# A change to a kernel

A Trainium2 kernel in raw Bass. Each change is traced through the code before it is run; then its result is given, and at the end why.

## The inputs

From the reference program:

~~~python
D_MODEL = 2048
BATCH = 1
SEQ = 256
DEPTH = 1
HEAD_DIM = 128
MIX_WIDTH = D_MODEL
N_HEADS = MIX_WIDTH // HEAD_DIM
N_HEADS_MOBA = N_HEADS // 2
N_HEADS_DIL = N_HEADS - N_HEADS_MOBA
W_MOBA = N_HEADS_MOBA * HEAD_DIM
W_DIL = N_HEADS_DIL * HEAD_DIM
QKV_SPLITS = (W_MOBA, 2 * W_MOBA, 3 * W_MOBA, 3 * W_MOBA + W_DIL, 3 * W_MOBA + 2 * W_DIL)
ROT_DIM = HEAD_DIM // 4
ROPE_THETA = 500000.0
MOBA_BLOCK = 256
MOBA_TOPK = 3
MOBA_QCHUNK = 32
DIL_PAIRS = ((128, 1), (512, 4), (2048, 16))
DIL_BLOCK = 128
D_FF = 4 * D_MODEL
CONV_WIDTH = 3
RMS_EPS = 1e-6
SCALE = HEAD_DIM ** -0.5
NEG = -1e30
kernel_name = 'hymba_moba_dilated_convffn_block'
_drawn_inputs = setup_inputs
def setup_inputs(seed: int = 0) -> dict:
    key = jax.random.key(seed)
    ks = jax.random.split(key, 14)
    f32 = jnp.float32
    def nrm(k, shape, scale):
        return jax.random.normal(k, shape, f32) * scale
    def gain(k, n):
        return 1.0 + 0.02 * jax.random.normal(k, (DEPTH, n), f32)
    return {
        'x': jax.random.normal(ks[0], (BATCH, SEQ, D_MODEL), f32),
        'positions': jnp.broadcast_to(jnp.arange(SEQ, dtype=jnp.int32), (BATCH, SEQ)),
        'attn_pre_g': gain(ks[1], D_MODEL),
        'w_qkv': nrm(ks[2], (DEPTH, D_MODEL, 3 * MIX_WIDTH), D_MODEL ** -0.5),
        'moba_out_g': gain(ks[3], W_MOBA),
        'dil_out_g': gain(ks[4], W_DIL),
        'w_o': nrm(ks[5], (DEPTH, MIX_WIDTH, D_MODEL), MIX_WIDTH ** -0.5),
        'attn_post_g': gain(ks[6], D_MODEL),
        'ffn_pre_g': gain(ks[7], D_MODEL),
        'w_gate': nrm(ks[8], (DEPTH, D_MODEL, D_FF), D_MODEL ** -0.5),
        'w_up': nrm(ks[9], (DEPTH, D_MODEL, D_FF), D_MODEL ** -0.5),
        'conv_w': nrm(ks[10], (DEPTH, CONV_WIDTH, D_FF), CONV_WIDTH ** -0.5),
        'conv_b': nrm(ks[11], (DEPTH, D_FF), 0.01),
        'w_down': nrm(ks[12], (DEPTH, D_FF, D_MODEL), D_FF ** -0.5),
        'ffn_post_g': gain(ks[13], D_MODEL),
    }
def setup_inputs(seed=0):
    import zlib
    import numpy as np
    out = dict(_drawn_inputs(seed))
    spreads = {}
    factors = {'moba_out_g': 17.632,
     'dil_out_g': 16.813,
     'attn_post_g': 3.406,
     'ffn_pre_g': 3.417,
     'conv_b': 24.02,
     'ffn_post_g': 16.659}
    for name, (base, spread) in spreads.items():
        noise = np.random.default_rng([zlib.crc32(name.encode()), seed]).standard_normal(out[name].shape)
        drawn = base * np.exp(spread * noise) if base else spread * noise
        out[name] = __import__('jax').numpy.asarray(drawn.astype(out[name].dtype))
    for name, factor in factors.items():
        out[name] = (out[name] * factor).astype(out[name].dtype)
    return out
~~~

## The kernel

This version passes the check below. Parts that the changes do not touch are left out, as marked.

~~~python
from contextlib import ExitStack
import concourse.bass as bass
from concourse import mybir
ALU = mybir.AluOpType
ACT = mybir.ActivationFunctionType
AX_X = mybir.AxisListType.X
F32 = mybir.dt.float32
F32R = mybir.dt.float32r
I32 = mybir.dt.int32
P = 128
SEQ = 256
D = 2048
DFF = 4 * D
DH = 128
HEADS = D // DH
GROUP_HEADS = HEADS // 2
GROUP_W = GROUP_HEADS * DH
TT = SEQ // P
KT = D // P
FT = DFF // P
CHUNK = 512
CT = CHUNK // P
QUADS = HEADS // CT
CHUNKS_PER_GROUP = GROUP_W // CHUNK
UNIT = 1024
RING = 4
CHUNK_UNITS = KT // 2
QUAD_UNITS = 3 * CHUNK_UNITS
OUT_CHUNKS = D // CHUNK
O_START = QUADS * QUAD_UNITS
O_UNITS = OUT_CHUNKS * CHUNK_UNITS
F_START = O_START + O_UNITS
F_ITERS = DFF // CHUNK
F_UNITS = 2 * CHUNK_UNITS
D_START = F_START + F_ITERS * F_UNITS
D_UNITS = 8
D_ITERS = FT // 4
KEYS = 3 * P
SCALE = float(DH) ** -0.5
EPS = 1e-6
ROT = DH // 4
NEG = -1e30
TWO_PI_PARTS = (6.28125, 2029 / 2.0 ** 20, 3.019915981956753e-07)
ROUND_MAGIC = 12582912.0
PI = 3.1415925
def wait_from(eng, sem, value):
    if not isinstance(value, int) or value > 0:
        eng.wait_ge(sem, value)
class Chain:
    def __init__(self, eng, sem):
        self.eng, self.sem, self.base, self.n = eng, sem, 0, 0
    def link(self, ins):
        ins.then_inc(self.sem, 1)
        self.n += 1
    def settle(self):
        self.eng.wait_ge(self.sem, self.base + self.n)
    def mark(self):
        return self.n
    def enter(self, i, first, per_step):
        self.entry = self.base + self.n
        self.base = (i - first) * per_step + self.entry
        self.per_step, self.n = per_step, 0
    def leave(self, steps):
        assert self.n == self.per_step, (self.n, self.per_step)
        self.base, self.n = self.entry + steps * self.per_step, 0
def layer_kernel(nc, x, positions, attn_pre_g, w_qkv, moba_dil_g, w_o, attn_post_g, ffn_pre_g,
                 w_gate, w_up, conv, w_down, ffn_post_g, identity, score_mask, key_count,
                 rope_cols, out):
    with ExitStack() as ctx:
        def sb(name, shape, dt=F32):
            return ctx.enter_context(nc.sbuf_tensor(name, shape, dt))
        def sem(name):
            return ctx.enter_context(nc.semaphore(name))
# ... lines 74 to 80 left out
        ones = sb("ones", [P, P])
# ... lines 82 to 91 left out
        group_bc = sb("group_bc", [P, SEQ])
        minus_half = sb("minus_half", [P, TT])
        sumsq = sb("sumsq", [P, TT])
        var = sb("var", [P, TT])
# ... lines 96 to 102 left out
        KIB = 1024
        ARENA = 81 * KIB
        arena = sb("arena", [P, ARENA // 4])
        arena_at = nc.sbuf_base - ARENA
        plan = {"at": 0}
        def place(name, shape, dt=F32, at=None):
            if at is not None:
                plan["at"] = at
            size = 4
            for n in shape[1:]:
                size *= n
            t = nc.alloc_sbuf_tensor_at(name, shape, dt, offset=arena_at + plan["at"])
            plan["at"] += size
            assert plan["at"] <= ARENA, (name, plan["at"])
            return t
        mixT_hi = place("mixT_hi", [P, KT, SEQ], F32R, at=0)
        mixT_lo = place("mixT_lo", [P, KT, SEQ], F32R)
# ... lines 120 to 122 left out
        V = place("V", [P, TT, CHUNK])
        masked = place("masked", [P, KEYS])
        exps = place("exps", [P, KEYS])
        probs = place("probs", [P, KEYS])
        pT = place("pT", [P, KEYS])
        o_sq = place("o_sq", [P, SEQ])
        shuffled = [place(f"shuffled{s}", [ROT, SEQ]) for s in range(2)]
        mask_t = place("mask_t", [P, 2, KEYS])
        count_t = place("count_t", [P, 2, KEYS])
        row_max = sb("row_max", [P, TT])
# ... lines 133 to 149 left out
        psum = ctx.enter_context(nc.psum_tensor("psum", [P, 8 * CHUNK], F32))
        bank = [psum[:, b * CHUNK:(b + 1) * CHUNK] for b in range(8)]
        Q_BANK, K_BANK, V_BANK, S_BANK, O_BANK = 0, 2, 4, 6, 7
        GATE_BANKS, UP_BANKS = (0, 1, 4, 5), (2, 3, 6, 7)
        SSQ_COL = KEYS
# ... lines 155 to 168 left out
        s_var = sem("var_ready")
# ... lines 170 to 172 left out
        s_bc_copied = sem("broadcast_copied")
# ... lines 174 to 185 left out
        s_exp = sem("exps_ready")
        s_prob = sem("probs_ready")
        s_pT = sem("probs_transposed")
        s_pT_out = sem("pT_evacuated")
        s_pv = sem("pv_done")
        s_o_out = sem("o_evacuated")
        s_ssq = sem("head_sumsq_done")
        s_ssq_read = sem("head_sumsq_read")
        s_mix = sem("mix_ready")
        s_mix_hi = sem("mix_hi_ready")
        s_mix_lo = sem("mix_lo_ready")
# ... lines 197 to 212 left out
        s_store = sem("result_stored")
        s_dve = sem("dve_steps")
        s_pool = sem("pool_steps")
        o_units = ([(c, kp) for c in range(3) for kp in range(CHUNK_UNITS // 2)]
                   + [(c, kp) for c in range(3) for kp in range(CHUNK_UNITS // 2, CHUNK_UNITS)]
                   + [(3, kp) for kp in range(CHUNK_UNITS)])
        o_last = {c: max(m for m, (cc, _) in enumerate(o_units) if cc == c) for c in range(OUT_CHUNKS)}
        ATTEND_AT = (0, 4, 8, 12)
        ATTEND_TAIL = (0, 3, 6, 9)
        TAIL_UNITS = 12
        TAIL_END = TAIL_UNITS + RING - 1
        def q_done(i):
            return i * QUAD_UNITS + CHUNK_UNITS
        def k_done(i):
            return i * QUAD_UNITS + 2 * CHUNK_UNITS
        def v_done(i):
            return i * QUAD_UNITS + 3 * CHUNK_UNITS
        def y_done(c):
            return O_START + o_last[c] + 1
        def gate_done(i):
            return i * F_UNITS + (F_START + CHUNK_UNITS)
        def up_done(i):
            return i * F_UNITS + (F_START + F_UNITS)
        DOWN_DONE = D_START + D_ITERS * D_UNITS
# ... lines 237 to 245 left out
        def _(sp):
            def load(rnd, s, src, parts):
                wait_from(sp, s_lo, 4 * rnd + s - 3)
                dst = stage[s][:, :].rearrange("p (a n) -> p a n", a=parts)
                sp.dma_start(dst, src).then_inc(s_stage[s], 16)
# ... lines 251 to 254 left out
            def load_quad(i):
                for part in range(3):
                    col = (i // CHUNKS_PER_GROUP) * (3 * GROUP_W) + part * GROUP_W \
                        + (i % CHUNKS_PER_GROUP) * CHUNK
                    for kp in range(CHUNK_UNITS):
                        n = part * CHUNK_UNITS + kp
                        load(i * (QUAD_UNITS // RING) + n // RING, n % RING,
                             qkv_rows[:, 2 * kp:2 * kp + 2, bass.ds(col, CHUNK)], 2)
            def load_constants():
                sp.dma_start(cols[:, KT:2 * KT], ffn_pre_g).then_inc(s_const, 16)
                sp.dma_start(cols[:, 2 * KT:3 * KT], moba_dil_g).then_inc(s_const, 16)
                sp.dma_start(conv_c[:, :, :], conv).then_inc(s_const, 16)
                sp.dma_start(mask_t[:, :, :], score_mask.rearrange("g p k -> p g k")).then_inc(s_const, 16)
                sp.dma_start(count_t[:, :, :], key_count.rearrange("g p k -> p g k")).then_inc(s_const, 16)
                sp.dma_start(post_g[:, :], attn_post_g.to_broadcast((P, D))).then_inc(s_gain, 16)
                sp.dma_start(ffn_g[:, :], ffn_post_g.to_broadcast((P, D))).then_inc(s_gain, 16)
# ... lines 271 to 288 left out
            for t in range(TT):
                for c in (0, 2):
                    sp.wait_ge(s_res, t * OUT_CHUNKS + c + 1)
                    sp.dma_start(out_rows[:, t, c * CHUNK:(c + 1) * CHUNK],
                                 y_out[:, t, c * CHUNK:(c + 1) * CHUNK]).then_inc(s_store, 16)
            sp.wait_ge(s_store, 16 * OUT_CHUNKS * TT)
        @block.scalar
        def _(act):
# ... lines 297 to 300 left out
            def high_part(rnd, s):
                act.wait_ge(s_stage[s], 16 * (rnd + 1))
                wait_from(act, s_used, 4 * rnd + s - 3)
                nc.scalar.copy(w_hi[s][:, :], stage[s][:, :]).then_inc(s_hi, 1)
            def residual_high(b, done, gain):
                act.wait_ge(s_xT, done + b + 1)
                for kk in range(2):
                    k = 2 * b + kk
                    nc.scalar.activation(hT_hi[:, k, :], bank[UP_BANKS[b % 4]][:, kk * SEQ:(kk + 1) * SEQ],
                                         ACT.Copy, scale=cols[:, gain + k:gain + k + 1]).then_inc(s_hT_hi, 1)
            def residual_sumsq(t):
                nc.scalar.activation(trash[:, t, :], resid[:, t, :], ACT.Square,
                                     accum_out=sumsq[:, t:t + 1]).then_inc(s_sumsq, 1)
            def attend(i, n, at):
                for h in range(CT):
                    g = i * CT + (h - CT)
                    if n == at[h] + 4:
                        act.wait_ge(s_max, g + 1)
                        for t, (a, b) in enumerate(((0, P), (P, KEYS))):
                            nc.scalar.activation(exps[:, a:b], masked[:, a:b], ACT.Exp, scale=SCALE,
                                                 bias=neg_max[:, t:t + 1]).then_inc(s_exp, 1)
                    if n == at[h] + 6:
                        act.wait_ge(s_pT, g + 1)
                        nc.scalar.copy(pT[:, :], bank[O_BANK][:, 0:KEYS]).then_inc(s_pT_out, 1)
                    if n == at[h] + 7:
                        act.wait_ge(s_pv, g + 1)
                        nc.scalar.copy(oT[:, bass.ds(g, 1), :],
                                       bank[O_BANK][:, 0:SEQ]).then_inc(s_o_out, 1)
                        nc.scalar.activation(o_sq[:, :], bank[O_BANK][:, 0:SEQ],
                                             ACT.Square).then_inc(s_o_out, 1)
            def v_rows(i):
                act.wait_ge(s_used, v_done(i))
                for t in range(TT):
                    nc.scalar.activation(V[:, t, :], bank[V_BANK + t][:, :], ACT.Copy,
                                         scale=rms_row[:, t:t + 1]).then_inc(s_v_out, 1)
            def mix_high(half):
                act.wait_ge(s_mix, (half + 1) * CT)
                nc.scalar.copy(mixT_hi[:, half * CT:(half + 1) * CT, :],
                               oT[:, half * CT:(half + 1) * CT, :]).then_inc(s_mix_hi, 1)
# ... lines 340 to 366 left out
            def y_squares(c, t, b, signal):
                wait_from(act, signal, c * TT + t)
                nc.scalar.activation(chunk_trash[:, :], bank[b][:, :], ACT.Square,
                                     accum_out=y_sumsq[:, t, c:c + 1]).then_inc(signal, 1)
            for m in range(O_UNITS):
                high_part((O_START + m) // RING, m % RING)
                if m == 3:
                    v_rows(QUADS - 1)
                attend(QUADS, m, ATTEND_TAIL)
                if m == TAIL_END:
                    attend(QUADS, m + 1, ATTEND_TAIL)
                    mix_high(2)
                    mix_high(3)
                for c in range(OUT_CHUNKS - 1):
                    if m == min(o_last[c] + 4, O_UNITS - 1):
                        act.wait_ge(s_used, y_done(c))
                        for t in range(TT):
                            y_squares(c, t, 2 * c + t, s_y_sq)
            def high_parts_ahead(n0, n1):
                for n in range(n0, n1):
                    high_part((F_START + n) // RING, n % RING)
# ... lines 388 to 392 left out
            def gate_cross_out(i, n):
                j = n - 11
                if not 0 <= j < CT:
                    return
                act.wait_ge(s_used, gate_done(i))
                if not (isinstance(i, int) and i == 0 and j < 2):
                    act.wait_ge(s_gate_out, i * CT + (j - 1))
                nc.scalar.copy(gate_cross[j % 2][:, :],
                               bank[GATE_BANKS[j]][:, SEQ:2 * SEQ]).then_inc(s_gate_cross, 1)
            def up_cross_out(i, n):
                j = n - 3
                if not 0 <= j < CT:
                    return
                act.wait_ge(s_used, up_done(i))
                if not (isinstance(i, int) and i == 0 and j < 2):
                    act.wait_ge(s_up_sum, i * CT + (j - 1))
                nc.scalar.copy(up_cross[j % 2][:, :],
                               bank[UP_BANKS[j]][:, SEQ:2 * SEQ]).then_inc(s_up_cross, 1)
            def ffn_gelu(i, n):
                j = n - 12
                if not 0 <= j < CT:
                    return
                wait_from(act, s_up_out, i * CT)
                act.wait_ge(s_conv, i * CT + j + 1)
                nc.scalar.activation(act_g[:, j, :], conv_acc[j % 2][:, :],
                                     ACT.Gelu_apprx_tanh).then_inc(s_gelu, 1)
# ... lines 419 to 430 left out
            def ffn(i):
                for n in range(F_UNITS):
                    high_part(i * (F_UNITS // RING) + F_START // RING + n // RING, n % RING)
                    up_cross_out(i - 1, n)
                    gate_cross_out(i, n)
                    ffn_gelu(i, n)
# ... lines 437 to 457 left out
            def down_squares(t, half):
                b = (t * OUT_CHUNKS + 2 * half) * CHUNK
                nc.scalar.activation(square_out[:, 2 * t + half, :], psum[:, b:b + UNIT], ACT.Square,
                                     accum_out=y_sumsq[:, t, half:half + 1]).then_inc(s_d_sq, 1)
# ... lines 462 to 470 left out
            for t in range(TT):
                for c in (1, 3):
                    act.wait_ge(s_res, t * OUT_CHUNKS + c + 1)
                    act.dma_start(out_rows[:, t, c * CHUNK:(c + 1) * CHUNK],
                                  y_out[:, t, c * CHUNK:(c + 1) * CHUNK]).then_inc(s_store, 16)
        @block.gpsimd
        def _(pool):
            chain = Chain(pool, s_pool)
            nc.gpsimd.memset(ones[:, :], 1.0).then_inc(s_ones, 1)
            nc.gpsimd.memset(minus_half[:, :], -0.5).then_inc(s_half, 1)
            pool.wait_ge(s_half, 1)
            def inverse_root(k, dst=rms_row):
                pool.wait_ge(s_var, k + 1)
                nc.gpsimd.tensor_tensor(dst[:, :], var[:, :], minus_half[:, :], ALU.pow).then_inc(s_rms, 1)
            inverse_root(0)
            pool.wait_ge(s_table, 1)
            def rotate(idx, t, h):
                sh = shuffled[h % 2]
                pool.wait_ge(s_shuf, idx + 1)
                chain.link(nc.gpsimd.tensor_tensor(t[0:ROT, h, :], t[0:ROT, h, :], rope_cos[:, :], ALU.mult))
                chain.link(nc.gpsimd.tensor_tensor(sh[:, :], sh[:, :], rope_sin[:, :], ALU.mult))
                chain.settle()
                nc.gpsimd.tensor_tensor(t[0:ROT, h, :], t[0:ROT, h, :], sh[:, :], ALU.add).then_inc(s_rope, 1)
            def rotate_quad(i):
                for part, t in enumerate((qT, kT)):
                    for h in range(CT):
                        rotate(i * (2 * CT) + part * CT + h, t, h)
            rotate_quad(0)
            with pool.Fori(1, QUADS - 1) as i:
                chain.enter(i, 1, 4 * CT)
                rotate_quad(i)
            chain.leave(QUADS - 2)
            inverse_root(1, group_row)
            rotate_quad(QUADS - 1)
            inverse_root(2, group_row)
            inverse_root(3)
            inverse_root(4)
            def scale_gelu(i, j):
                pool.wait_ge(s_gelu, i * CT + j + 1)
                nc.gpsimd.tensor_tensor(act_g[:, j, :], act_g[:, j, :], rms_bc[:, :],
                                        ALU.mult).then_inc(s_gelu_rms, 1)
            pool.wait_ge(s_bc_copied, 4)
            with pool.Fori(0, F_ITERS) as i:
                for j in range(CT):
                    scale_gelu(i, j)
            for t in range(TT):
                pool.wait_ge(s_var, 6 + t)
                nc.gpsimd.tensor_tensor(rms_row[:, t:t + 1], var[:, t:t + 1], minus_half[:, t:t + 1],
                                        ALU.pow).then_inc(s_rms, 1)
        @block.vector
        def _(dve):
            chain = Chain(dve, s_dve)
            def low_part(rnd, s):
                dve.wait_ge(s_hi, 4 * rnd + s + 1)
                wait_from(dve, s_used, 4 * rnd + s - 3)
                nc.vector.tensor_tensor(w_lo[s][:, :], stage[s][:, :], w_hi[s][:, :].bitcast(F32),
                                        ALU.subtract).then_inc(s_lo, 1)
            def residual_low(b, done, gain):
                dve.wait_ge(s_hT_hi, done + 2 * b + 2)
                for kk in range(2):
                    k = 2 * b + kk
                    nc.vector.scalar_tensor_tensor(
                        out=hT_lo[:, k, :], in0=bank[UP_BANKS[b % 4]][:, kk * SEQ:(kk + 1) * SEQ],
                        scalar=cols[:, gain + k:gain + k + 1], in1=hT_hi[:, k, :].bitcast(F32),
                        op0=ALU.mult, op1=ALU.subtract).then_inc(s_hT_lo, 1)
            def mean_square(width):
                nc.vector.tensor_scalar(var[:, :], sumsq[:, :], 1.0 / width, EPS,
                                        ALU.mult, ALU.add).then_inc(s_var, 1)
            def diagonals(k, factor=rms_row):
                dve.wait_ge(s_rms, k + 1)
                for t in range(TT):
                    nc.vector.tensor_scalar(diag[:, t, :], ident[:, :], factor[:, t:t + 1], None,
                                            ALU.mult).then_inc(s_diag, 1)
            def keep_broadcast(k, dst, b):
                dve.wait_ge(s_bc, k + 1)
                nc.vector.tensor_copy(dst[:, :], bank[b][:, 0:SEQ]).then_inc(s_bc_copied, 1)
# ... lines 547 to 565 left out
            nc.vector.tensor_scalar(cos_arg[:, :], cos_arg[:, :], -1.0, 1.5707963267948966,
                                    ALU.mult, ALU.add).then_inc(s_angle, 1)
            dve.wait_ge(s_boot, 16 * 2)
            def sign_sines():
                dve.wait_ge(s_sin, 2)
                nc.vector.tensor_scalar(rope_sin[:, :], rope_sin[:, :], rope_c[:, 1:2], None,
                                        ALU.mult).then_inc(s_table, 1)
            def attend(i, n, at, group):
                for h in range(CT):
                    g = i * CT + (h - CT)
                    if n == at[h] + 4:
                        dve.wait_ge(s_score, g + 1)
                        chain.link(nc.vector.tensor_tensor(masked[:, :], bank[S_BANK][:, 0:KEYS],
                                                           mask_t[:, group, :], ALU.add))
                        chain.settle()
                        for t, (a, b) in enumerate(((0, P), (P, KEYS))):
                            chain.link(nc.vector.tensor_reduce(row_max[:, t:t + 1], masked[:, a:b], AX_X,
                                                               ALU.max))
                        chain.settle()
                        nc.vector.tensor_scalar(neg_max[:, :], row_max[:, :], -SCALE, None,
                                                ALU.mult).then_inc(s_max, 1)
                    if n == at[h] + 5:
                        dve.wait_ge(s_exp, 2 * g + 2)
                        for t, (a, b) in enumerate(((0, P), (P, KEYS))):
                            chain.link(nc.vector.tensor_tensor_reduce(
                                probs[:, a:b], exps[:, a:b],
                                count_t[:, group, a:b],
                                1.0, 0.0, ALU.mult, ALU.add, den[:, t:t + 1]))
                        chain.settle()
                        chain.link(nc.vector.reciprocal(rden[:, :], den[:, :]))
                        chain.settle()
                        for t, (a, b) in enumerate(((0, P), (P, KEYS))):
                            nc.vector.tensor_scalar(probs[:, a:b], probs[:, a:b], rden[:, t:t + 1], None,
                                                    ALU.mult).then_inc(s_prob, 1)
            def take_head(i, part, h):
                t, b, done, left = ((qT, Q_BANK, q_done, s_q_out), (kT, K_BANK, k_done, s_k_out))[part]
                dve.wait_ge(s_used, done(i))
                wait_from(dve, s_score, i * CT + (h - CT + 1)
                          if not (isinstance(i, int) and i == 0) else 0)
                nc.vector.tensor_tensor(t[:, h, :], bank[b + h // 2][:, (h % 2) * SEQ:(h % 2 + 1) * SEQ],
                                        rms_bc[:, :], ALU.mult).then_inc(left, 1)
                dve.wait_ge(left, i * CT + h + 1)
                idx = i * (2 * CT) + part * CT + h
                wait_from(dve, s_rope, idx - 1 if not (isinstance(i, int) and i == 0 and part == 0 and h < 2)
                          else 0)
                nc.vector.tensor_copy(wait_carrier[:, :], t[0:ROT, h, 0:1])
                nc.vector.stream_shuffle(shuffled[h % 2][:, :], t[0:ROT, h, :],
                                         [(c + ROT // 2) % ROT for c in range(ROT)]).then_inc(s_shuf, 1)
            Q_AT, K_AT = (12, 13, 14, 18), (19, 20, 21, 22)
            def group_stats(g):
                dve.wait_ge(s_ssq, (g + 1) * GROUP_HEADS)
                a = SSQ_COL + g * 2 * GROUP_HEADS
                chain.link(nc.vector.tensor_reduce(
                    sumsq[:, :], bank[O_BANK][:, a:a + 2 * GROUP_HEADS].rearrange("p (h t) -> p t h", t=TT),
                    AX_X, ALU.add))
                chain.settle()
                mean_square(GROUP_W)
            def mix_heads(half):
                for k in range(half * CT, (half + 1) * CT):
                    nc.vector.scalar_tensor_tensor(out=oT[:, k, :], in0=oT[:, k, :],
                                                   scalar=cols[:, 2 * KT + k:2 * KT + k + 1],
                                                   in1=group_bc[:, :], op0=ALU.mult,
                                                   op1=ALU.mult).then_inc(s_mix, 1)
            def mix_low(half):
                dve.wait_ge(s_mix_hi, half + 1)
                sl = slice(half * CT, (half + 1) * CT)
                nc.vector.tensor_tensor(mixT_lo[:, sl, :], oT[:, sl, :], mixT_hi[:, sl, :].bitcast(F32),
                                        ALU.subtract).then_inc(s_mix_lo, 1)
            def quad(i):
                first = isinstance(i, int) and i == 0
                last = isinstance(i, int) and i == QUADS - 1
                for n in range(QUAD_UNITS):
                    if first and n < KT // 2:
                        residual_low(n, 0, 0)
                    low_part(i * (QUAD_UNITS // RING) + n // RING, n % RING)
                    if first and n == 5:
                        sign_sines()
                    if first and n == 10:
# ... lines 644 to 647 left out
                    if first and n == 12:
                        keep_broadcast(0, rms_bc, S_BANK)
                        dve.wait_ge(s_bc_copied, 1)
                    if last and n == 0:
                        group_stats(0)
                        diagonals(1, group_row)
                    if last and n == 3:
                        keep_broadcast(1, group_bc, O_BANK)
                        dve.wait_ge(s_bc_copied, 2)
                    if last and n in (7, 10):
                        mix_heads((n - 7) // 3)
                    if last and n in (10, 14):
# ... lines 660 to 674 left out
            def take_y(c, t, k):
                dve.wait_ge(s_y_sq, k + 1)
                nc.vector.tensor_tensor(y_gain[:, t, c * CHUNK:(c + 1) * CHUNK], bank[2 * c + t][:, :],
                                        post_g[:, c * CHUNK:(c + 1) * CHUNK], ALU.mult).then_inc(s_y_out, 1)
            dve.wait_ge(s_gain, 32)
            for m in range(O_UNITS):
                low_part((O_START + m) // RING, m % RING)
                attend(QUADS, m, ATTEND_TAIL, 1)
                if m == TAIL_END:
                    group_stats(1)
                    diagonals(2, group_row)
                    keep_broadcast(2, group_bc, S_BANK)
                    dve.wait_ge(s_bc_copied, 3)
                    mix_heads(2)
                    mix_heads(3)
                    mix_low(2)
                    mix_low(3)
                for c in range(OUT_CHUNKS - 1):
                    if m == min(o_last[c] + 4, O_UNITS - 1):
                        for t in range(TT):
# ... lines 695 to 697 left out
            c = OUT_CHUNKS - 1
            dve.wait_ge(s_y_sq, OUT_CHUNKS * TT)
            chain.link(nc.vector.tensor_reduce(sumsq[:, :], y_sumsq[:, :, :], AX_X, ALU.add))
            chain.settle()
            mean_square(D)
            take_y(c, 0, c * TT)
            dve.wait_ge(s_rms, 4)
            dve.wait_ge(s_y_out, (OUT_CHUNKS - 1) * TT)
            def add_y(c):
                cs = slice(c * CHUNK, (c + 1) * CHUNK)
                for t in range(TT):
                    nc.vector.scalar_tensor_tensor(out=resid[:, t, cs], in0=y_gain[:, t, cs],
                                                   scalar=rms_row[:, t:t + 1], in1=resid[:, t, cs],
                                                   op0=ALU.mult, op1=ALU.add).then_inc(s_resid, 1)
            def take_gate(i, n):
                j = n - 11
# ... lines 714 to 717 left out
                def col(w):
                    return conv_c[:, w, bass.ds(f, 1)]
# ... lines 720 to 776 left out
            def ffn(i):
                for n in range(F_UNITS):
                    low_part(i * (F_UNITS // RING) + F_START // RING + n // RING, n % RING)
                    take_up(i - 1, n)
                    take_gate(i, n)
# ... lines 782 to 786 left out
            def down(i):
                for n in range(D_UNITS):
                    if n % 4 == 0:
                        kk = n // 4
                        dve.wait_ge(s_a_hi, i * 2 + kk + 1)
                        nc.vector.tensor_tensor(a_lo[kk][:, :, :], aT[:, bass.ds(i * 4 + 2 * kk, 2), :],
                                                a_hi[kk][:, :, :].bitcast(F32), ALU.subtract).then_inc(s_a_lo, 1)
                    low_part(i * (D_UNITS // RING) + D_START // RING + n // RING, n % RING)
                    if isinstance(i, int) and i == 0 and n == RING - 1:
                        for j in range(CT):
                            take_up(F_ITERS - 1, 3 + j)
# ... lines 798 to 800 left out
            def take_down(t, half):
                b = (t * OUT_CHUNKS + 2 * half) * CHUNK
                hs = slice(half * UNIT, (half + 1) * UNIT)
                nc.vector.tensor_tensor(y_out[:, t, hs], psum[:, b:b + UNIT], ffn_g[:, hs],
                                        ALU.mult).then_inc(s_d_out, 1)
# ... lines 806 to 826 left out
        def _(pe):
            def transpose_residual(b, b_done):
                if b >= 4:
                    pe.wait_ge(s_hT_lo, b_done + 2 * (b - 4) + 2)
                for kk in range(2):
                    for t in range(TT):
                        k = 2 * b + kk
                        ins = nc.tensor.transpose(bank[UP_BANKS[b % 4]][:, kk * SEQ + t * P:kk * SEQ + (t + 1) * P],
                                                  resid[:, t, k * P:(k + 1) * P], ident[:, :])
                ins.then_inc(s_xT, 1)
            def broadcast(k, b):
                pe.wait_ge(s_diag, (k + 1) * TT)
                for t in range(TT):
                    ins = nc.tensor.matmul(bank[b][:, t * P:(t + 1) * P], ones[:, :], diag[:, t, :],
                                           start=True, stop=True)
                ins.then_inc(s_bc, 1)
            def column_unit(rnd, s, kp, first_bank):
# ... lines 844 to 855 left out
                ins.then_inc(s_used, 1)
            def split_unit(rnd, s, kp, banks):
                pe.wait_ge(s_lo, 4 * rnd + s + 1)
                for kk in range(2):
                    k = 2 * kp + kk
                    for j in range(CT):
                        w = slice(kk * CHUNK + j * P, kk * CHUNK + (j + 1) * P)
                        nc.tensor.matmul(bank[banks[j]][:, :], w_hi[s][:, w], hT[:, k, :, :],
                                         start=(k == 0), stop=False, skip_group_check=True)
                        ins = nc.tensor.matmul(bank[banks[j]][:, SEQ:2 * SEQ], w_lo[s][:, w],
                                               hT_hi[:, k, :], start=False, stop=(k == KT - 1),
                                               skip_group_check=True)
                ins.then_inc(s_used, 1)
            def row_unit(rnd, s, kp, banks, hi, lo, last):
                pe.wait_ge(s_lo, 4 * rnd + s + 1)
                for kk in range(2):
                    k = 2 * kp + kk
                    w = slice(kk * CHUNK, (kk + 1) * CHUNK)
                    for t in range(TT):
                        ts = slice(t * P, (t + 1) * P)
                        o = bank[banks + t][:, :]
                        nc.tensor.matmul(o, lo[:, k, ts], w_hi[s][:, w], start=(k == 0), stop=False,
                                         skip_group_check=True)
                        nc.tensor.matmul(o, hi[:, k, ts], w_lo[s][:, w], start=False, stop=False,
                                         skip_group_check=True)
                        ins = nc.tensor.matmul(o, hi[:, k, ts], w_hi[s][:, w], start=False, stop=last and kk == 1,
                                               skip_group_check=True)
                ins.then_inc(s_used, 1)
            def attend(i, n, at):
                for h in range(CT):
                    g = i * CT + (h - CT)
                    hs = slice(h * DH, (h + 1) * DH)
                    if n == at[h] + 3:
                        pe.wait_ge(s_pT_out, g + 1)
                        pe.wait_ge(s_v_out, i * TT)
                        o = bank[O_BANK]
                        nc.tensor.matmul(o[:, 0:P], V[:, 0, hs], pT[:, 0:P], start=True, stop=True)
                        nc.tensor.matmul(o[:, P:SEQ], V[:, 0, hs], pT[:, P:SEQ], start=True, stop=False)
                        nc.tensor.matmul(o[:, P:SEQ], V[:, 1, hs], pT[:, SEQ:KEYS], start=False,
                                         stop=True).then_inc(s_pv, 1)
                    if n == at[h] + 4:
                        pe.wait_ge(s_o_out, 2 * g + 2)
                        for t in range(TT):
                            ins = nc.tensor.matmul(bank[O_BANK][:, bass.ds(g * 2 + (SSQ_COL + t), 1)],
                                                   o_sq[:, t * P:(t + 1) * P], ones[:, 0:1],
                                                   start=True, stop=True)
                        ins.then_inc(s_ssq, 1)
                for h in range(CT):
                    g = i * CT + (h - CT)
                    if n == at[h]:
                        pe.wait_ge(s_rope, i * (2 * CT) + (h - CT + 1))
                        o = bank[S_BANK]
                        nc.tensor.matmul(o[:, 0:P], qT[:, h, 0:P], kT[:, h, 0:P], start=True, stop=True)
                        nc.tensor.matmul(o[:, P:KEYS], qT[:, h, P:SEQ], kT[:, h, :], start=True,
                                         stop=True).then_inc(s_score, 1)
                    if n == at[h] + 2:
                        pe.wait_ge(s_prob, 2 * g + 2)
                        for j in range(3):
                            ins = nc.tensor.transpose(bank[O_BANK][:, j * P:(j + 1) * P],
                                                      probs[:, j * P:(j + 1) * P], ident[:, :])
                        ins.then_inc(s_pT, 1)
            pe.wait_ge(s_boot, 16 * 2)
            pe.wait_ge(s_ones, 1)
            def quad(i):
                first = isinstance(i, int) and i == 0
                last = isinstance(i, int) and i == QUADS - 1
                for n in range(QUAD_UNITS):
# ... lines 923 to 942 left out
                    if first and n == 9:
                        broadcast(0, S_BANK)
                    if last and n == 0:
                        broadcast(1, O_BANK)
                    if last and n == 2:
                        pe.wait_ge(s_bc_copied, 2)
                    if not first:
                        attend(i, n, ATTEND_AT)
            pe.wait_ge(s_x[0], 16 * TT)
            for b in range(2):
                transpose_residual(b, 0)
            quad(0)
            with pe.Fori(1, QUADS - 1) as i:
                quad(i)
            quad(QUADS - 1)
            pe.wait_ge(s_mix_lo, 2)
            pe.wait_ge(s_q_out, QUADS * CT)
            for m, (c, kp) in enumerate(o_units):
                if m == 4:
                    pe.wait_ge(s_k_out, QUADS * CT)
                if m == 8:
                    pe.wait_ge(s_v_out, QUADS * TT)
                if m == TAIL_UNITS:
                    attend(QUADS, m, ATTEND_TAIL)
                    attend(QUADS, m + 1, ATTEND_TAIL)
                    broadcast(2, S_BANK)
                    pe.wait_ge(s_bc_copied, 3)
                    pe.wait_ge(s_mix_lo, 4)
                row_unit((O_START + m) // RING, m % RING, kp, 2 * c, mixT_hi, mixT_lo, m == o_last[c])
                if m < TAIL_UNITS:
                    attend(QUADS, m, ATTEND_TAIL)
            def transpose_updated(b):
                pe.wait_ge(s_resid, (b // 2 + 1) * TT)
                transpose_residual(b, KT)
            pe.wait_ge(s_y_out, (OUT_CHUNKS - 1) * TT)
            for b in range(2):
                transpose_updated(b)
            def ffn(i):
                first = isinstance(i, int) and i == 0
                for n in range(F_UNITS):
# ... lines 983 to 986 left out
                    if first and n == CHUNK_UNITS:
                        pe.wait_ge(s_hT_lo, 2 * KT)
                        broadcast(3, S_BANK)
                        pe.wait_ge(s_bc_copied, 4)
                    if not first and n == CHUNK_UNITS:
                        pe.wait_ge(s_up_sum, i * CT)
                    split_unit(i * (F_UNITS // RING) + F_START // RING + n // RING, n % RING,
                               n % CHUNK_UNITS, (GATE_BANKS, UP_BANKS)[n // CHUNK_UNITS])
                    if first and n < 6:
                        if n == 0:
                            pe.wait_ge(s_y_out, OUT_CHUNKS * TT)
                        transpose_updated(n + 2)
            ffn(0)
            with pe.Fori(1, F_ITERS) as i:
                ffn(i)
            def down_rows_of(n, t, first):
                kk, half, s, k = n // 4, n % 2, n % RING, (n // 2) % 2
                ts = slice(t * P, (t + 1) * P)
                for a, w in ((a_lo, w_hi), (a_hi, w_lo), (a_hi, w_hi)):
                    for c in range(2):
                        ins = nc.tensor.matmul(
                            bank[t * OUT_CHUNKS + 2 * half + c], a[kk][:, k, ts],
                            w[s][:, c * CHUNK:(c + 1) * CHUNK],
                            start=(first and n < 2 and a is a_lo), stop=False, skip_group_check=True)
                return ins
# ... lines 1012 to 1045 left out
def _columns(v):
    import numpy as np
    return np.ascontiguousarray(np.asarray(v).reshape(-1, P).T)
def _shape_constants():
# ... lines 1050 to 1059 left out
    rope = np.stack([np.tile(freq, 2), np.repeat(np.float32([-1, 1]), half)], axis=1).astype(np.float32)
    return np.eye(P, dtype=np.float32), mask, count.astype(np.float32), rope
def kernel(x, positions, attn_pre_g, w_qkv, moba_out_g, dil_out_g, w_o, attn_post_g,
# ... lines 1063 to 1086 left out
    for name, a in arrays.items():
        a = np.ascontiguousarray(a)
        feeds[f"in_{name}"] = a
        args.append(nc.dram_tensor(f"in_{name}", a.shape, mybir.dt.from_np(a.dtype), kind="ExternalInput").ap())
    args.append(nc.dram_tensor("out", (SEQ, D), F32, kind="ExternalOutput").ap())
# ... lines 1092 to 1095 left out
~~~

## The check

Each version is built for the chip and then run in the instruction-level simulator with its race detector on. The run must end, and the outputs must be finite and agree with the reference within bounds. A version can fail by a data race, a semaphore race, a deadlock, NaN or inf, wrong values, a read of memory that it has not written, or a refusal by the build. The simulator fills memory that was never written with NaN and refuses most reads of bytes that still belong to an earlier tile.

## Change 1, to the kernel above

~~~diff
--- before.py
+++ after.py
@@ -126,6 +126,7 @@
         probs = place("probs", [P, KEYS])
         pT = place("pT", [P, KEYS])
         o_sq = place("o_sq", [P, SEQ])
+        sq_sum = [place(f"sq_sum{g}", [P, SEQ]) for g in range(2)]
         shuffled = [place(f"shuffled{s}", [ROT, SEQ]) for s in range(2)]
         mask_t = place("mask_t", [P, 2, KEYS])
         count_t = place("count_t", [P, 2, KEYS])
@@ -189,8 +190,8 @@
         s_pT_out = sem("pT_evacuated")
         s_pv = sem("pv_done")
         s_o_out = sem("o_evacuated")
-        s_ssq = sem("head_sumsq_done")
-        s_ssq_read = sem("head_sumsq_read")
+        s_sq_sum = sem("squares_added")
+        s_ssq = sem("group_sumsq_done")
         s_mix = sem("mix_ready")
         s_mix_hi = sem("mix_hi_ready")
         s_mix_lo = sem("mix_lo_ready")
@@ -213,14 +214,15 @@
         s_store = sem("result_stored")
         s_dve = sem("dve_steps")
         s_pool = sem("pool_steps")
-        o_units = ([(c, kp) for c in range(3) for kp in range(CHUNK_UNITS // 2)]
-                   + [(c, kp) for c in range(3) for kp in range(CHUNK_UNITS // 2, CHUNK_UNITS)]
-                   + [(3, kp) for kp in range(CHUNK_UNITS)])
+        HALF = CHUNK_UNITS // 2
+        o_units = ([(c, kp) for c in range(OUT_CHUNKS) for kp in range(HALF)]
+                   + [(c, kp) for c in range(OUT_CHUNKS) for kp in range(HALF, CHUNK_UNITS)])
         o_last = {c: max(m for m, (cc, _) in enumerate(o_units) if cc == c) for c in range(OUT_CHUNKS)}
         ATTEND_AT = (0, 4, 8, 12)
-        ATTEND_TAIL = (0, 3, 6, 9)
-        TAIL_UNITS = 12
-        TAIL_END = TAIL_UNITS + RING - 1
+        ATTEND_TAIL = (-4, -1, 2, 4)
+        GROUP_AT = 10
+        LAST_CHUNK_AT = (OUT_CHUNKS - 1) * HALF
+        GROUP_B_AT = OUT_CHUNKS * HALF
         def q_done(i):
             return i * QUAD_UNITS + CHUNK_UNITS
         def k_done(i):
@@ -319,13 +321,14 @@
                         for t, (a, b) in enumerate(((0, P), (P, KEYS))):
                             nc.scalar.activation(exps[:, a:b], masked[:, a:b], ACT.Exp, scale=SCALE,
                                                  bias=neg_max[:, t:t + 1]).then_inc(s_exp, 1)
-                    if n == at[h] + 6:
+                    if n == at[h] + 7:
                         act.wait_ge(s_pT, g + 1)
                         nc.scalar.copy(pT[:, :], bank[O_BANK][:, 0:KEYS]).then_inc(s_pT_out, 1)
-                    if n == at[h] + 7:
+                    if n == at[h] + 8:
                         act.wait_ge(s_pv, g + 1)
                         nc.scalar.copy(oT[:, bass.ds(g, 1), :],
                                        bank[O_BANK][:, 0:SEQ]).then_inc(s_o_out, 1)
+                        act.wait_ge(s_sq_sum, g + 2)
                         nc.scalar.activation(o_sq[:, :], bank[O_BANK][:, 0:SEQ],
                                              ACT.Square).then_inc(s_o_out, 1)
             def v_rows(i):
@@ -373,10 +376,8 @@
                 if m == 3:
                     v_rows(QUADS - 1)
                 attend(QUADS, m, ATTEND_TAIL)
-                if m == TAIL_END:
-                    attend(QUADS, m + 1, ATTEND_TAIL)
-                    mix_high(2)
-                    mix_high(3)
+                if m in (GROUP_AT + 6, GROUP_AT + 7):
+                    mix_high(m - GROUP_AT - 4)
                 for c in range(OUT_CHUNKS - 1):
                     if m == min(o_last[c] + 4, O_UNITS - 1):
                         act.wait_ge(s_used, y_done(c))
@@ -478,6 +479,9 @@
             chain = Chain(pool, s_pool)
             nc.gpsimd.memset(ones[:, :], 1.0).then_inc(s_ones, 1)
             nc.gpsimd.memset(minus_half[:, :], -0.5).then_inc(s_half, 1)
+            nc.gpsimd.memset(sq_sum[0][:, :], 0.0).then_inc(s_sq_sum, 1)
+            nc.gpsimd.memset(sq_sum[1][:, :], 0.0).then_inc(s_sq_sum, 1)
+            pool.wait_ge(s_sq_sum, 2)
             pool.wait_ge(s_half, 1)
             def inverse_root(k, dst=rms_row):
                 pool.wait_ge(s_var, k + 1)
@@ -491,17 +495,29 @@
                 chain.link(nc.gpsimd.tensor_tensor(sh[:, :], sh[:, :], rope_sin[:, :], ALU.mult))
                 chain.settle()
                 nc.gpsimd.tensor_tensor(t[0:ROT, h, :], t[0:ROT, h, :], sh[:, :], ALU.add).then_inc(s_rope, 1)
-            def rotate_quad(i):
+            def add_squares(i, h, group):
+                g = i * CT + (h - CT)
+                pool.wait_ge(s_o_out, 2 * g + 2)
+                pool.wait_ge(s_sq_sum, g + 2)
+                nc.gpsimd.tensor_tensor(sq_sum[group][:, :], sq_sum[group][:, :], o_sq[:, :],
+                                        ALU.add).then_inc(s_sq_sum, 1)
+            def rotate_quad(i, group):
                 for part, t in enumerate((qT, kT)):
                     for h in range(CT):
+                        if group is not None and part == 0 and h in (0, 1):
+                            add_squares(i, h, group)
                         rotate(i * (2 * CT) + part * CT + h, t, h)
-            rotate_quad(0)
+                        if group is not None and part == 0 and h in (2, 3):
+                            add_squares(i, h, group)
+            rotate_quad(0, None)
             with pool.Fori(1, QUADS - 1) as i:
                 chain.enter(i, 1, 4 * CT)
-                rotate_quad(i)
+                rotate_quad(i, 0)
             chain.leave(QUADS - 2)
             inverse_root(1, group_row)
-            rotate_quad(QUADS - 1)
+            rotate_quad(QUADS - 1, 1)
+            for h in range(CT):
+                add_squares(QUADS, h, 1)
             inverse_root(2, group_row)
             inverse_root(3)
             inverse_root(4)
@@ -586,6 +602,8 @@
                                                 ALU.mult).then_inc(s_max, 1)
                     if n == at[h] + 5:
                         dve.wait_ge(s_exp, 2 * g + 2)
+                        if isinstance(i, int) and i == QUADS:
+                            dve.wait_ge(s_pT, g)
                         for t, (a, b) in enumerate(((0, P), (P, KEYS))):
                             chain.link(nc.vector.tensor_tensor_reduce(
                                 probs[:, a:b], exps[:, a:b],
@@ -613,13 +631,9 @@
                                          [(c + ROT // 2) % ROT for c in range(ROT)]).then_inc(s_shuf, 1)
             Q_AT, K_AT = (12, 13, 14, 18), (19, 20, 21, 22)
             def group_stats(g):
-                dve.wait_ge(s_ssq, (g + 1) * GROUP_HEADS)
-                a = SSQ_COL + g * 2 * GROUP_HEADS
-                chain.link(nc.vector.tensor_reduce(
-                    sumsq[:, :], bank[O_BANK][:, a:a + 2 * GROUP_HEADS].rearrange("p (h t) -> p t h", t=TT),
-                    AX_X, ALU.add))
-                chain.settle()
-                mean_square(GROUP_W)
+                dve.wait_ge(s_ssq, g + 1)
+                nc.vector.tensor_scalar(var[:, :], bank[O_BANK][:, SSQ_COL:SSQ_COL + TT], 1.0 / GROUP_W, EPS,
+                                        ALU.mult, ALU.add).then_inc(s_var, 1)
             def mix_heads(half):
                 for k in range(half * CT, (half + 1) * CT):
                     nc.vector.scalar_tensor_tensor(out=oT[:, k, :], in0=oT[:, k, :],
@@ -637,6 +651,9 @@
                 for n in range(QUAD_UNITS):
                     if first and n < KT // 2:
                         residual_low(n, 0, 0)
+                    if last and n == 6:
+                        keep_broadcast(1, group_bc, O_BANK)
+                        dve.wait_ge(s_bc_copied, 2)
                     low_part(i * (QUAD_UNITS // RING) + n // RING, n % RING)
                     if first and n == 5:
                         sign_sines()
@@ -648,12 +665,9 @@
                     if first and n == 12:
                         keep_broadcast(0, rms_bc, S_BANK)
                         dve.wait_ge(s_bc_copied, 1)
-                    if last and n == 0:
+                    if last and n == 4:
                         group_stats(0)
                         diagonals(1, group_row)
-                    if last and n == 3:
-                        keep_broadcast(1, group_bc, O_BANK)
-                        dve.wait_ge(s_bc_copied, 2)
                     if last and n in (7, 10):
                         mix_heads((n - 7) // 3)
                     if last and n in (10, 14):
@@ -678,17 +692,18 @@
                                         post_g[:, c * CHUNK:(c + 1) * CHUNK], ALU.mult).then_inc(s_y_out, 1)
             dve.wait_ge(s_gain, 32)
             for m in range(O_UNITS):
+                if m == GROUP_AT + 5:
+                    keep_broadcast(2, group_bc, S_BANK)
+                    dve.wait_ge(s_bc_copied, 3)
                 low_part((O_START + m) // RING, m % RING)
                 attend(QUADS, m, ATTEND_TAIL, 1)
-                if m == TAIL_END:
+                if m == GROUP_AT + 4:
                     group_stats(1)
                     diagonals(2, group_row)
-                    keep_broadcast(2, group_bc, S_BANK)
-                    dve.wait_ge(s_bc_copied, 3)
-                    mix_heads(2)
-                    mix_heads(3)
-                    mix_low(2)
-                    mix_low(3)
+                if m in (GROUP_AT + 5, GROUP_AT + 6):
+                    mix_heads(m - GROUP_AT - 3)
+                if m in (GROUP_AT + 6, GROUP_AT + 7):
+                    mix_low(m - GROUP_AT - 4)
                 for c in range(OUT_CHUNKS - 1):
                     if m == min(o_last[c] + 4, O_UNITS - 1):
                         for t in range(TT):
@@ -881,11 +896,18 @@
                         ins = nc.tensor.matmul(o, hi[:, k, ts], w_hi[s][:, w], start=False, stop=last and kk == 1,
                                                skip_group_check=True)
                 ins.then_inc(s_used, 1)
+            def group_squares(g):
+                pe.wait_ge(s_sq_sum, (g + 1) * GROUP_HEADS + 2)
+                for t in range(TT):
+                    ins = nc.tensor.matmul(bank[O_BANK][:, SSQ_COL + t:SSQ_COL + t + 1],
+                                           sq_sum[g][:, t * P:(t + 1) * P], ones[:, 0:1],
+                                           start=True, stop=True)
+                ins.then_inc(s_ssq, 1)
             def attend(i, n, at):
                 for h in range(CT):
                     g = i * CT + (h - CT)
                     hs = slice(h * DH, (h + 1) * DH)
-                    if n == at[h] + 3:
+                    if n == at[h] + 4:
                         pe.wait_ge(s_pT_out, g + 1)
                         pe.wait_ge(s_v_out, i * TT)
                         o = bank[O_BANK]
@@ -893,13 +915,8 @@
                         nc.tensor.matmul(o[:, P:SEQ], V[:, 0, hs], pT[:, P:SEQ], start=True, stop=False)
                         nc.tensor.matmul(o[:, P:SEQ], V[:, 1, hs], pT[:, SEQ:KEYS], start=False,
                                          stop=True).then_inc(s_pv, 1)
-                    if n == at[h] + 4:
+                    if n == at[h] + 5:
                         pe.wait_ge(s_o_out, 2 * g + 2)
-                        for t in range(TT):
-                            ins = nc.tensor.matmul(bank[O_BANK][:, bass.ds(g * 2 + (SSQ_COL + t), 1)],
-                                                   o_sq[:, t * P:(t + 1) * P], ones[:, 0:1],
-                                                   start=True, stop=True)
-                        ins.then_inc(s_ssq, 1)
                 for h in range(CT):
                     g = i * CT + (h - CT)
                     if n == at[h]:
@@ -908,7 +925,7 @@
                         nc.tensor.matmul(o[:, 0:P], qT[:, h, 0:P], kT[:, h, 0:P], start=True, stop=True)
                         nc.tensor.matmul(o[:, P:KEYS], qT[:, h, P:SEQ], kT[:, h, :], start=True,
                                          stop=True).then_inc(s_score, 1)
-                    if n == at[h] + 2:
+                    if n == at[h] + 3:
                         pe.wait_ge(s_prob, 2 * g + 2)
                         for j in range(3):
                             ins = nc.tensor.transpose(bank[O_BANK][:, j * P:(j + 1) * P],
@@ -943,11 +960,15 @@
                     if first and n == 9:
                         broadcast(0, S_BANK)
                     if last and n == 0:
+                        group_squares(0)
+                    if last and n == 2:
                         broadcast(1, O_BANK)
-                    if last and n == 2:
+                    if last and n == 3:
                         pe.wait_ge(s_bc_copied, 2)
                     if not first:
                         attend(i, n, ATTEND_AT)
+                    if last:
+                        attend(QUADS, n - QUAD_UNITS, ATTEND_TAIL)
             pe.wait_ge(s_x[0], 16 * TT)
             for b in range(2):
                 transpose_residual(b, 0)
@@ -962,15 +983,18 @@
                     pe.wait_ge(s_k_out, QUADS * CT)
                 if m == 8:
                     pe.wait_ge(s_v_out, QUADS * TT)
-                if m == TAIL_UNITS:
-                    attend(QUADS, m, ATTEND_TAIL)
-                    attend(QUADS, m + 1, ATTEND_TAIL)
+                if m == GROUP_B_AT:
+                    pe.wait_ge(s_mix_lo, 3)
+                if m == GROUP_B_AT + HALF // 2:
+                    pe.wait_ge(s_mix_lo, 4)
+                if m == LAST_CHUNK_AT:
+                    pe.wait_ge(s_bc_copied, 3)
+                row_unit((O_START + m) // RING, m % RING, kp, 2 * c, mixT_hi, mixT_lo, m == o_last[c])
+                attend(QUADS, m, ATTEND_TAIL)
+                if m == GROUP_AT:
+                    group_squares(1)
+                if m == GROUP_AT + 1:
                     broadcast(2, S_BANK)
-                    pe.wait_ge(s_bc_copied, 3)
-                    pe.wait_ge(s_mix_lo, 4)
-                row_unit((O_START + m) // RING, m % RING, kp, 2 * c, mixT_hi, mixT_lo, m == o_last[c])
-                if m < TAIL_UNITS:
-                    attend(QUADS, m, ATTEND_TAIL)
             def transpose_updated(b):
                 pe.wait_ge(s_resid, (b // 2 + 1) * TT)
                 transpose_residual(b, KT)
~~~

### Trace

1. The diff in order.
   - `sq_sum[0..1]`, [128,256] fp32, is added to the arena, moving `shuffled`, `mask_t`, `count_t` up 2 KiB.
   - `s_ssq_read` goes, `s_sq_sum` comes.
   - `o_units` runs all four chunks over kp 0–3, then over kp 4–7. `ATTEND_TAIL` becomes (-4,-1,2,4). GROUP_AT=10, LAST_CHUNK_AT=12, GROUP_B_AT=16.
   - ScalarE: pT copy at +7, o copy at +8, then the square behind `s_sq_sum`; `mix_high` at m=16, 17.
   - GpSimd: two memsets, `add_squares`.
   - VectorE: a `s_pT` wait, new `group_stats`, moved `keep_broadcast`, `mix_heads`, `mix_low`.
   - TensorE: `group_squares`, later PV and transpose steps, tail head scores inside the last quad, new waits in the output projection.

2. Space. Growth is 2048 bytes. Lines 120–122 are left out, so the arena total cannot be formed exactly. The printed places come to 32768+4096+6144+1024+2048+6144 = 52224, and 54272 with the growth. The hidden places, if they hold the evident `oT`, `qT`, `kT`, add 24576, giving 78848 against 82944. Nothing printed exceeds the assert. Startup aliases on lines 133–149 are not shown.

3. First bytes of `sq_sum`. Who writes them before the first add? Both memsets do, and `pool.wait_ge(s_sq_sum, 2)` follows. All operands are SBUF, legal for GpSimd. An add for head g waits for g+2 and raises the count to g+3, so successive adds are ordered by a semaphore, which the Trainium skill on GPSIMD asks for only across cores.

4. `o_sq` reuse. ScalarE waits for `s_sq_sum` g+2 before squaring head g. For g=0 that is the memsets; for g=7 it is 9, the add of g=6; for g=15 it is 17, the add of g=14. The reader waits `s_o_out` 2g+2, covering both ScalarE instructions. Read and overwrite are ordered both ways.

5. Groups. `Fori(1, 3)` adds g=0..7 into `sq_sum[0]`; `rotate_quad(3, 1)` adds 8..11 and the last loop 12..15. `group_squares` waits 10 and 18, exactly the counts after g=7 and g=15. Chain links remain 2 per rotate, 16 per quad = `4 * CT`.

6. Can GpSimd order deadlock a quad? It runs add h0 (ScalarE n=8), rotate q0 (VectorE n=12), add h1 (n=12), q1, q2 (13, 14), add h2 (n=16), q3 (18), add h3 (n=20), then keys. ScalarE n=16 needs the add of h1, behind VectorE n=12; n=20 needs the add of h2, behind n=14. VectorE n=21 for k2 waits until k0 is rotated, so until ScalarE n=20. ScalarE n=20 needs unit 16 and the PV of TensorE n=16, which needs pT from ScalarE n=19, which needs the transpose of n=15 and VectorE n=17. Every arrow goes to earlier work.

7. Last quad, first units. TensorE n=0 does `group_squares(0)`; n=2 `broadcast(1, O_BANK)` waits `s_diag` 4 from VectorE n=4. `low_part(4)` and `low_part(5)` need last-quad units 0 and 1 consumed. `column_unit`'s call is left out, but units 0 and 1 precede step 2 in either placement. VectorE copies before `low_part(6)`, and TensorE n=3 waits `s_bc_copied` 2 before the transposes overwrite bank 7. VectorE reads the sums before the diagonals, so bank 7 is not shared at that time.

8. The tail pulled forward. Score g=12 at n=20 waits `s_rope` 29, which is k0 of the last quad. The previous score, g=11, left bank 6 before its probs, awaited at n=15. At n=23 the h0 transpose waits `s_prob` 26 (VectorE m=1), then h1's score waits `s_rope` 30. `low_part` at m=1 needs only the unit of n=21. ScalarE and VectorE steps start at m=0, so none of theirs falls at a negative m.

9. Is bank 6 overwritten too soon when h3's score is issued at m=4? h2's score is at m=2, and VectorE reads it at m=6. The score branch has no wait for that read. In the same call the first loop runs h1's `+5` branch: -1+5 = 4, `pe.wait_ge(s_o_out, 28)`. ScalarE gives 28 at m=7, and its m=6 first waited `s_max` 15 for h2, signalled after `masked` was formed. The order holds transitively. No cycle: ScalarE m=7 needs unit 3, and row unit 4 is already issued.

10. Other tail spacing. `probs` of h3 is written at VectorE m=9; h2's transpose comes after row unit 5, while `low_part(9)` proves only unit 5. The new `dve.wait_ge(s_pT, g)` with g=15 covers it. `exps` for h3 waits the max of VectorE m=8, behind the reads of m=7. `pT` for h1 at ScalarE m=6 waits the transpose of m=2, after PV h0 at m=0.

11. Bank 7 in the tail. h0: transpose n=23, PV m=0, drained at m=1 (`s_o_out` 26); h1: 2, 3, 4; h2: 5, 6, 7, the wait in the first loop before h3's transpose in the second; h3: 7, 8, 9. ScalarE partners at m=3/4, 6/7, 9/10, 11/12 need units at most 8, reached by TensorE m=9. PV h0 waits `s_v_out` 8 from ScalarE m=3, which needs all quad units.

12. Group B. At m=10 the sum goes to columns 384:386 of bank 7. VectorE m=14 needs unit 10; `broadcast(2)` at m=11 follows its diagonals; VectorE m=15 copies before its `low_part`; TensorE m=12 waits `s_bc_copied` 3 before chunk 3 starts on banks 6 and 7. Two `start=True, stop=True` matmuls on disjoint columns, each a finished group of its own, are safe: the Trainium skill on PSUM says the flag clears bits, not data.

13. Projection operands. m<16 uses k 0–7, covered by `s_mix_lo` 2. m=16, 17 use k 8–11, behind 3; m=18 uses k 12, behind 4. `mix_low(2)` is VectorE m=16, needing unit 12 and ScalarE `mix_high(2)`; `mix_low(3)` is m=17. Each follows its `s_mix` count, 12 and 16. No wait points ahead. `o_last` is 19, 23, 27, 31; squares at 23, 27, 31 have their units.

14. Values. Summing squares over heads in fp32, then contracting with ones, gives the same per-token sum; 1/GROUP_W and EPS enter once. Matmul M=128, N=1 is legal, and VectorE takes one PSUM input.

15. Weighing: no fault found. The riskiest access is h3's score into bank 6 at m=4, closed by `pe.wait_ge(s_o_out, 2 * g + 2)` for h1 through ScalarE's `s_max` wait. The remaining doubt is unseen arena aliases and hidden lines. The forecast is a pass.

Verdict before the run: it passes the check (chance of passing: 86 in 100).

### Result

The version passed the check. It also gave the right result on a Trainium2 chip.

## Why change 1 passed

A near version failed with a data race:

~~~text
RaceCondition: Single-core race (core 0)
WRITE(probs_57) without proper synchronization with prior op READ(probs_57) which is PE instruction #2147, but this WRITE is only synchronized with PE instructions through #2146.
Prior Instruction I-5764 :  PE Matmult wait:S[probs_ready]>=30 out=[dt.float32@psum_set+3584:[[4096, 128], [1, 128]]] in=[dt.float32@ident_set:[[128, 128], [1, 128]], dt.float32@probs_57_set:[[384, 128], [1, 128]]] start_tensor_calc=True stop_tensor_calc=True is_transpose=True tile_size=(128, 128) tile_position=(0, 0) 
[cut]
~~~

From that version to this one:

~~~diff
--- before.py
+++ after.py
@@ -603,4 +603,6 @@
                     if n == at[h] + 5:
                         dve.wait_ge(s_exp, 2 * g + 2)
+                        if isinstance(i, int) and i == QUADS:
+                            dve.wait_ge(s_pT, g)
                         for t, (a, b) in enumerate(((0, P), (P, KEYS))):
                             chain.link(nc.vector.tensor_tensor_reduce(
~~~

The tightest place is the reuse of `probs` between the last two tail heads. `ATTEND_TAIL = (-4, -1, 2, 4)` puts h2's transposes (g=14) after row unit 5 on TensorE, and h3's (g=15) write of `probs` at m=9 on VectorE. `low_part` at m=9 waits for `s_used` three short of its own index, which proves row units through 5 only. The transposes come just after that unit. `s_exp` adds nothing: ScalarE issues h3's exps at m=8, before it waits for h2's `s_pT` at m=9.

`dve.wait_ge(s_pT, g)` with g=15 asks for the transposes of g=0..14, so the overwrite follows the read. Without it the near version raced: the message names a Matmult with `wait:S[probs_ready]>=30` (2*14+2), reading `probs_57` as instruction #2147, while the write is synchronized through #2146, likely the last matmul of row unit 5. The rule is the message's: a write must be synchronized with the prior read on the other engine.

In the kernel before the change, h2's transposes came at m=8 and h3's write at m=14, where `low_part` proved unit 10. The other tail heads are covered: m=4 proves unit 0 (read at n=23), m=7 proves unit 3 (read at m=2).

The trace in hindsight. The forecast was right. Step 10 decided it: h3's `probs` at m=9, `low_part(9)` proving only unit 5, and the new `s_pT` wait at 15, exactly the pair of the near version's message. Step 15 gave its "riskiest access" to h3's score instead, which is also closed. The sums in step 2, the counts 10 and 18 in step 5 and the `o_last` values in step 13 recount correctly. Step 2 guessed the hidden arena tensors, and steps 6 and 7 leaned on unprinted calls of `column_unit` and `take_head`. The pass settles the build's space check and the doubt about arena aliases in the simulator; the chip run gave the right result.

To carry over. When a change tightens the spacing of pipelined heads that share one buffer, recompute for each neighbouring pair which unit the writer's wait proves, and check that the last reader was issued before that unit or has its own wait.
